# A change to a kernel

A Trainium2 kernel in Tile. Each change is traced through the code before it is run; then its result is given, and at the end why.

## The inputs

From the reference program:

~~~python
D_MODEL = 1024
BATCH = 1
SEQ = 256
DEPTH = 2
N_A_LAYERS = max(1, DEPTH // 2)
N_B_LAYERS = DEPTH - N_A_LAYERS
D_RNN = 1536
N_RNN_BLOCKS = 16
RNN_BLOCK = D_RNN // N_RNN_BLOCKS
CONV_WIDTH = 4
RGLRU_C = 8.0
D_FF = -(-8 * D_MODEL // (3 * 256)) * 256
N_HEADS = 16
N_KV_GROUPS = 4
HEADS_PER_GROUP = N_HEADS // N_KV_GROUPS
D_QK = 96
D_V = 64
ROPE_DIMS = D_QK // 4
ROPE_THETA = 500000.0
CMP_BLOCK = 32
CMP_STRIDE = 16
CMP_HIDDEN = 256
SEL_BLOCK = 64
SEL_TOPK = 8
WINDOW = 512
Q_BLOCK = 128
N_BRANCH = 3
EPS = 1e-6
DEPTH_2 = 1
CHUNK = 64
N_PREV_CHUNKS = 8
BAND = (N_PREV_CHUNKS + 1) * CHUNK
HEAD_DIM = 64
H_A = 8
H_B = 4
V_DIM_B = 2 * HEAD_DIM
W_A = H_A * HEAD_DIM
QK_B = H_B * 2 * HEAD_DIM
W_B = H_B * V_DIM_B
REL_CLIP = 128
N_REL = 2 * REL_CLIP + 1
ROT_DIM = HEAD_DIM // 4
D_FF_2 = 4 * D_MODEL
LN_EPS = 1e-5
RMS_EPS = 1e-5
NEG_INF = -1e30
DEEPNORM_ALPHA = (2.0 * DEPTH_2) ** 0.25
DEEPNORM_BETA = (8.0 * DEPTH_2) ** -0.25
N_GATES = 2
def setup_inputs(seed=0):
    out = dict(first_inputs(seed))
    for name, value in second_inputs(seed + 1).items():
        if name != "x":
            out[name + "_2"] = value
    return out
def setup_inputs(seed=0):
    import zlib
    import numpy as np
    out = dict(_drawn_inputs(seed))
    spreads = {}
    factors = {'norm_g': 3.971,
     'a_conv_b': 3.758,
     'a_b_ra': 8.0,
     'a_b_ix': 8.0,
     'kv_norm_g': 8.0,
     'cmp_pos_k': 8.0,
     'cmp_pos_v': 12.178,
     'b_gate_bias': 52.41,
     'b_gate_2': 6.33,
     'rel_bias_2': 2.995,
     'lambda_q1_2': 8.0,
     'lambda_k1_2': 8.0,
     'lambda_q2_2': 46.568,
     'lambda_k2_2': 36.936,
     'subln_g_2': 5.672,
     'ln1_b_2': 2.708,
     'ln2_b_2': 2.798}
    for name, (base, spread) in spreads.items():
        noise = np.random.default_rng([zlib.crc32(name.encode()), seed]).standard_normal(out[name].shape)
        drawn = base * np.exp(spread * noise) if base else spread * noise
        out[name] = __import__('jax').numpy.asarray(drawn.astype(out[name].dtype))
    for name, factor in factors.items():
        out[name] = (out[name] * factor).astype(out[name].dtype)
    return out
~~~

## The kernel

This version passes the check below. Parts that the changes do not touch are left out, as marked.

~~~python
from contextlib import ExitStack
import numpy as np
import concourse.bass as bass
import concourse.tile as tile
from concourse import mybir
F32 = mybir.dt.float32
F32R = mybir.dt.float32r
I32 = mybir.dt.int32
AF = mybir.ActivationFunctionType
ALU = mybir.AluOpType
AX = mybir.AxisListType
PSUM = bass.MemoryType.PSUM
P = 128
T = 256
DM = 1024
KD = 8
DR = 1536
NR = 12
DFF = 2816
# ... lines 20 to 26 stand in the diff
NEG = -1.0e30
EPS1 = 1e-6
EPS2 = 1e-5
ALPHA = 2.0 ** 0.25
PW = 1024
QK_SCALE = 96.0 ** -0.5
HM = 72
CV = {}
_cv_n = 0
def _cv(name, n):
    global _cv_n
    CV[name] = _cv_n
    _cv_n += n
for _n, _w in (
    ("g00", 8), ("g01", 8), ("g10", 8), ("g11", 8), ("gkv", 8), ("gfin", 8),
    ("l1g", 8), ("l1b", 8), ("l2g", 8), ("l2b", 8),
    ("cw", 48), ("cb", 12), ("bra", 12), ("bix", 12), ("lam", 12),
# ... lines 44 to 49 left out
for _n, _w in (("ident", 128), ("tri", 128), ("cos", 256), ("sin", 256), ("cmk", 32), ("cm01", 32)):
# ... lines 51 to 56 left out
def _proj_cols(base, h0):
    rope = np.concatenate([base + _perm96(h)[1] for h in range(h0, h0 + 4)])
    r0 = np.concatenate([base + _perm96(h)[0] for h in (h0, h0 + 1)])
    r1 = np.concatenate([base + _perm96(h)[0] for h in (h0 + 2, h0 + 3)])
    return rope, r0, r1
def stream_order():
    o = []
    km = lambda n: o.extend([(n, i) for i in range(4)])
    km("win_k")
    o.extend([("win", j) for j in (4, 5, 6, 7, 8, 9, 12, 13)])
    o.extend([("gra", 0), ("gix", 0), ("win", 10), ("win", 11), ("gra", 1), ("gix", 1), ("win", 14), ("win", 15),
              ("gra", 2), ("gix", 2), ("win", 16), ("win", 17), ("gra", 3), ("gix", 3), ("win", 18), ("win", 19),
              ("win", 20), ("win", 21), ("wout", 0), ("wout", 1), ("win", 22), ("win", 23)])
    o.extend([("wout", k) for k in range(2, 12)])
    def ffn(l):
        km(f"gu{l}_k")
        for f in range(2, NF):
            o.extend([(f"gu{l}", f), (f"gu{l}", NF + f)])
            if f >= 3:
                o.append((f"dn{l}", f - 3))
        o.extend([(f"dn{l}", f) for f in range(NF - 3, NF)])
    ffn(0)
    km("kv_k")
    o.append(("kv", "vc1"))
    km("v1")
    o.extend([("kv", n) for n in ("ks_rope", "ks_r0", "ks_r1", "kw_rope", "kw_r0", "kw_r1")])
    o.extend([("w1k", i) for i in range(8)])
    o.extend([("w1v", i) for i in range(4)])
    for g in range(4):
        o.extend([("q", g, n) for n in range(3)])
    o.extend([("wo", k) for k in range(8)])
    ffn(1)
    km("qb_k")
    o.extend([("in2", j) for j in range(16, 20)])
    km("vb")
    o.extend([("in2", j) for j in range(0, 8)])
    km("va")
    o.extend([("in2", 24 + j) for j in range(8)])
    o.extend([("in2", 32), ("wab", 0), ("in2", 33), ("wab", 1)])
    for m in range(2, 8):
        o.extend([("wo2", m - 2), ("in2", 32 + m), ("wab", m)])
    o.extend([("wo2", 6), ("wo2", 7)])
    km("f1_k")
    o.extend([("f1", 4), ("f1", 5)])
# ... lines 101 to 117 stand in the diff
    kv = d["kv_w"]
    kc = _proj_cols(0, 0)
    ks = _proj_cols(640, 0)
    kw = _proj_cols(1280, 0)
    kvc = {
        "kc_rope": kc[0], "kc_r0": kc[1], "kc_r1": kc[2],
        "vc0": 384 + np.arange(128), "vc1": 512 + np.arange(128),
        "ks_rope": ks[0], "ks_r0": ks[1], "ks_r1": ks[2],
        "kw_rope": kw[0], "kw_r0": kw[1], "kw_r1": kw[2],
    }
    wv1 = np.concatenate([kv[:, 1024:1280], kv[:, 1664:1920]], 1)
    wq = d["b_w_q"][0]
    in2 = d["w_in_2"][0]
    pk = np.concatenate([np.arange(32, 96), np.arange(0, 32)])
    w1k = d["cmp_w1_k"].reshape(32, 96, 256)[:, pk, :]
    w1v = d["cmp_w1_v"].reshape(16, 128, 256)
    ar = lambda j: np.arange(j * 128, j * 128 + 128)
    def mo(w, cols):
        k = w.shape[0] // 128
        return w[:, cols].reshape(k, 128, 128).transpose(1, 0, 2).reshape(128, k * 128)
    def kmaj(w, cl, i):
        x = np.concatenate([w[i * 256:(i + 1) * 256, c] for c in cl], 1)
        return x.reshape(2, 128, 512).transpose(1, 0, 2).reshape(128, 1024)
    def band(wb, g):
# ... lines 142 to 144 left out
        return np.concatenate([dn[128 * a:128 * a + 128, 128 * b:128 * b + 128] for b, a in BANDS], 1)
    for idx, key in enumerate(order):
        t = key[0]
        if t == "win_k":
            a = kmaj(w_in, [ar(j) for j in range(4)], key[1])
        elif t == "win":
            a = mo(w_in, ar(key[1]))
        elif t == "gra":
            a = band(d["a_w_ra"][0], key[1])
        elif t == "gix":
            a = band(d["a_w_ix"][0], key[1])
        elif t == "wout":
            a = d["a_w_out"][0][key[1] * 128:(key[1] + 1) * 128]
        elif t in ("gu0_k", "gu1_k"):
            a = kmaj(d["ffn_w_gu"][int(t[2])], [ar(0), ar(NF), ar(1), ar(NF + 1)], key[1])
        elif t in ("gu0", "gu1"):
            a = mo(d["ffn_w_gu"][int(t[2])], ar(key[1]))
        elif t in ("dn0", "dn1"):
            a = d["ffn_w_down"][int(t[2])][key[1] * 128:(key[1] + 1) * 128]
        elif t == "kv_k":
            a = kmaj(kv, [kvc[n] for n in ("kc_rope", "vc0", "kc_r0", "kc_r1")], key[1])
        elif t == "kv":
            a = mo(kv, kvc[key[1]])
        elif t in ("v1", "vb", "va"):
            w = {"v1": wv1, "vb": in2[:, 2560:3072], "va": in2[:, 1024:1536]}[t]
            a = w[key[1] * 256:(key[1] + 1) * 256].reshape(2, 128, 512).transpose(1, 0, 2).reshape(128, 1024)
        elif t == "w1k":
            a = w1k[key[1] * 4:key[1] * 4 + 4].transpose(1, 0, 2).reshape(96, 1024)
        elif t == "w1v":
            a = w1v[key[1] * 4:key[1] * 4 + 4].transpose(1, 0, 2).reshape(128, 1024)
        elif t == "q":
            a = mo(wq, _proj_cols(0, 4 * key[1])[key[2]])
        elif t == "wo":
            a = d["b_w_o"][0][key[1] * 128:(key[1] + 1) * 128]
        elif t == "qb_k":
            a = kmaj(in2, [ar(12 + j) for j in range(4)], key[1])
        elif t == "in2":
            a = mo(in2, ar(key[1]))
        elif t == "wab":
            a = np.concatenate([mo(d["w_branch_a_2"][0], ar(key[1])), mo(d["w_branch_b_2"][0], ar(key[1]))], 1)
        elif t == "wo2":
            a = d["w_out_2"][0][key[1] * 128:(key[1] + 1) * 128]
        elif t == "f1_k":
            a = kmaj(d["w_ff1_2"][0], [ar(j) for j in range(4)], key[1])
        elif t == "f1":
# ... lines 190 to 197 stand in the diff
    return out.reshape(n // 2, P, 2 * PW)
BANDS = ((0, 0), (0, 1), (1, 0), (1, 1), (1, 2), (2, 1), (2, 2))
def pack_small(d):
    cv = np.zeros((P, _cv_n), np.float32)
    def put(name, a):
        a = np.asarray(a, np.float32)
        if a.ndim == 1:
            a = a.reshape(-1, 128).T if a.size >= 128 else a[:, None]
        cv[:a.shape[0], CV[name]:CV[name] + a.shape[1]] = a
    for l in range(2):
        for j in range(2):
            put(f"g{l}{j}", d["norm_g"][l, j])
    put("gkv", d["kv_norm_g"])
# ... lines 211 to 213 left out
    put("l2g", d["ln2_g_2"][0])
    put("l2b", d["ln2_b_2"][0])
    put("cw", d["a_conv_w"][0].reshape(4, 12, 128).transpose(2, 0, 1).reshape(128, 48))
    put("cb", d["a_conv_b"][0])
    put("bra", d["a_b_ra"][0].reshape(-1))
    put("bix", d["a_b_ix"][0].reshape(-1))
# ... lines 220 to 223 left out
    cv[:, CV["tiny"]] = 1e-30
    cv[:, CV["hpi"]] = np.pi / 2
    inv2 = np.float32(500000.0) ** (-np.arange(0, 16, 2, dtype=np.float32) / np.float32(16))
    for u in (0, 64):
        cv[u:u + 8, CV["invf"]] = inv2
        cv[u + 8:u + 16, CV["invf"]] = inv2
        cv[u:u + 8, CV["sgn2"]] = -1.0
        cv[u + 8:u + 16, CV["sgn2"]] = 1.0
    for j in range(4):
        cv[32 * j:32 * j + 32, CV["bmask"] + j] = 0.5
    cb = np.zeros((P, _cb_n), np.float32)
    q = np.arange(128)
    cb[:, CB["ident"]:CB["ident"] + 128] = np.eye(128)
    cb[:, CB["tri"]:CB["tri"] + 128] = np.where(q[None, :] <= q[:, None], 0.0, NEG)
    inv = np.float32(500000.0) ** (-np.arange(12, dtype=np.float32) * np.float32(2) / np.float32(24))
    ang = (np.arange(T, dtype=np.float32)[None, :] * inv[:, None]).astype(np.float64)
    for j in range(4):
# ... lines 241 to 246 left out
        cb[32 * j:32 * j + 32, CB["cos"]:CB["cos"] + T] = c
        cb[32 * j:32 * j + 32, CB["sin"]:CB["sin"] + T] = s
    for qt in range(2):
        ok = (np.arange(NC)[None, :] * 16 + 31) <= (q[:, None] + 128 * qt)
        cb[:, CB["cmk"] + 16 * qt:CB["cmk"] + 16 * qt + NC] = np.where(ok, 0.0, NEG)
        cb[:, CB["cm01"] + 16 * qt:CB["cm01"] + 16 * qt + NC] = np.where(ok, 1.0, 0.0)
    pk = np.concatenate([np.arange(32, 96), np.arange(0, 32)])
    posk = np.ascontiguousarray(d["cmp_pos_k"][:, pk].T)
    posv = np.concatenate([d["cmp_pos_v"].T, d["cmp_pos_v"].T], 0)
    w2k = np.zeros((P, 2, 128), np.float32)
    src = d["cmp_w2_k"].reshape(2, 128, 96).transpose(1, 0, 2)
    w2k[:, :, 0:64] = src[:, :, 32:96]
    w2k[:, :, 96:128] = src[:, :, 0:32]
    w2v = d["cmp_w2_v"].reshape(2, 128, 64).transpose(1, 0, 2)
    wg = d["b_w_q"][0][:, 1536:1584].reshape(8, 128, 48).transpose(1, 0, 2)
    rel = d["rel_bias_2"][0]
    ext = np.concatenate([np.repeat(rel[:, 256:257], 127, 1), rel[:, ::-1]], 1)
    win = np.lib.stride_tricks.sliding_window_view(ext[:, :383], 256, axis=1)
    bias = win[:, ::-1, :].transpose(1, 0, 2)
    lamv = np.broadcast_to(
# ... lines 267 to 273 stand in the diff
    def __init__(self, g):
        self.g = g
        self.done = False
    def step(self):
        if not self.done:
            try:
                next(self.g)
            except StopIteration:
                self.done = True
class _Locks:
    def __init__(self):
        self.n = {}
    def hold(self, name, cap=1, n=1):
        while self.n.get(name, 0) + n > cap:
            yield
        self.n[name] = self.n.get(name, 0) + n
    def drop(self, name, n=1):
        self.n[name] -= n
class Build:
    locks = _Locks
    RAWB = 4
    SPB = 6
    LA = 4
    LAD = 3
    def __init__(self, ctx, tc, aps, dbg=None):
        self.tc = tc
# ... lines 300 to 306 stand in the diff
        self.hi_i = self.lo_i = 0
        self.pool_lo = set()
        self.pos = 0
        self.gens = []
        mk = lambda name, bufs=1, **k: ctx.enter_context(tc.tile_pool(name=name, bufs=bufs, **k))
        self.cp = mk("consts")
        self.wp = mk("weights")
        self.hp = mk("stream")
        self.psp = mk("psum", space=PSUM)
    def dump(self, name, src, rows=None):
        k = "dbg_" + name
        if k in self.ap:
            self.nc.sync.dma_start(self.ap[k], src)
    def spawn(self, g):
        h = _Gen(g)
        self.gens.append(h)
        return h
    def tick(self):
        for h in list(self.gens):
            h.step()
        self.gens = [h for h in self.gens if not h.done]
    def ensure(self, h):
        n = 0
        while not h.done:
            self.tick()
            n += 1
            assert n < 1000, "stuck"
    def _dma_to(self, c):
        n = (len(self.order) + 1) // 2
        while self.dma_i <= min(c, n - 1):
            i = self.dma_i
            t = self.wp.tile([P, 2, PW], F32, tag="raw", name=f"raw{i}", bufs=self.RAWB)
            src = self.ap["ws"][i].rearrange("p (a n) -> p a n", a=2)
            if i < 2:
                c = 4 if i == 0 else 2
                w = 2 * PW // c
                for a in range(c):
                    o = a * w
                    self.nc.sync.dma_start(t.rearrange("p a n -> p (a n)")[:, o:o + w],
                                           self.ap["ws"][i][:, o:o + w])
# ... lines 347 to 350 left out
    def _dims(self, key):
        if key[0] == "w1k":
            return 96, PW
        if key[0] in ("gra", "gix"):
            return P, 896
        return P, PW
    def _hi_to(self, i):
        while self.hi_i <= min(i, len(self.order) - 1):
            j = self.hi_i
            self._dma_to(j // 2)
            r, n = self._dims(self.order[j])
            src = self.raw[j // 2][:r, j & 1, :n]
            hi = self.wp.tile([P, PW], F32R, tag="whi", name=f"whi{j}", bufs=self.SPB)
            for s in self._parts(j, n):
                self.nc.scalar.activation(hi[:r, s], src[:, s], AF.Copy)
            self.sp[j] = hi
            self.hi_i += 1
    def _lo_to(self, i):
        while self.lo_i <= min(i, len(self.order) - 1):
            j = self.lo_i
            self._hi_to(j)
            r, n = self._dims(self.order[j])
# ... lines 373 to 375 left out
            eng = self.nc.gpsimd if self.order[j] in self.pool_lo else self.nc.vector
            for s in self._parts(j, n):
                eng.tensor_tensor(lo[:r, s], src[:, s], hi[:r, s].bitcast(F32), ALU.subtract)
            self.sp[j] = (hi, lo)
            self.lo_i += 1
    def _parts(self, j, n):
        c = 2 if j < 2 else 1
        return [slice(a * n // c, (a + 1) * n // c) for a in range(c)]
    def take(self, key):
        i = self.pos
        assert self.order[i] == key, (self.order[i], key)
        self.pos += 1
        self._dma_to((i + self.LA) // 2 + self.LAD)
        self._hi_to(i + self.LA)
        self._lo_to(i + self.LA - 1)
        return self.sp.pop(i)
    def bank(self, i, cols=512, name="ps"):
        return self.psp.tile([P, cols], F32, tag=f"b{i}", name=f"{name}_b{i}", bufs=1)
    def mm(self, out, lhsT, rhs, start, stop):
        self.nc.tensor.matmul(out, lhsT, rhs, start=start, stop=stop, skip_group_check=True)
    def mm3(self, out, w, a, start, stop):
        (wh, wl), (ah, al) = w, a
        self.mm(out, wh, ah, start, False)
        self.mm(out, wh, al, False, False)
        self.mm(out, wl, ah, False, stop)
    def blk(self, w, b):
        s = slice(b * 128, (b + 1) * 128)
        return w[0][:, s], w[1][:, s]
    def m_outer(self, key, out, act, kn=8, w=None, b0=0):
        if w is None:
            w = self.take(key)
        for k in range(kn):
            self.mm3(out, self.blk(w, b0 + k), act(k), k == 0, k == kn - 1)
            if k % 4 == 3:
                self.tick()
    def k_first(self, name, outs, act):
        for i in range(4):
            w = self.take((name, i))
            for kk in range(2):
                k = 2 * i + kk
                for m in range(4):
                    out, first = outs[m]
                    self.mm3(out, self.blk(w, kk * 4 + m), act(k), first and k == 0, k == 7)
                self.tick()
    def k_outer(self, key, accs, act, first, last):
        w = self.take(key)
        for m in range(8):
            out, st = accs[m]
            self.mm3(out, self.blk(w, m), act, first and st, last)
            if m % 4 == 3:
                self.tick()
    def accs_pairs(self, banks):
        ts = [self.bank(b, name="acc") for b in banks]
        out = []
        for m in range(8):
            out.append((ts[m // 2][:, (m & 1) * T:(m & 1) * T + T], m & 1 == 0))
        return ts, out
    def col(self, name, j=0, n=1, rows=slice(0, P)):
        c = CV[name] + j
        return self.cv[rows, c:c + n]
    def load_consts(self):
        nc, ap = self.nc, self.ap
        cp = self.cp
        self.hT = self.hp.tile([P, KD, T], F32, name="hT")
        for i in range(4):
            nc.scalar.dma_start(self.hT[:, 2 * i:2 * i + 2], ap["x"][:, 2 * i:2 * i + 2])
            if i == 0:
                self.cv = cp.tile([P, _cv_n], F32, name="cv")
                nc.scalar.dma_start(self.cv, ap["cv"])
        self.cb = cp.tile([P, _cb_n], F32, name="cb")
        nc.scalar.dma_start(self.cb, ap["cb"])
        cbs = lambda n, w: self.cb[:, CB[n]:CB[n] + w]
        self.ident = cbs("ident", 128)
# ... lines 449 to 451 left out
    def load_consts2(self):
# ... lines 453 to 458 left out
        tri = self.cb[:, CB["tri"]:CB["tri"] + 128]
# ... lines 460 to 465 left out
    def newton(self, pool, v, n, name):
        nc = self.nc
        t = pool.tile([P, n], F32, tag=f"nw_t{n}", name=name + "_t", bufs=2)
        y = pool.tile([P, n], F32, tag=f"nw_y{n}", name=name + "_y", bufs=2)
        nc.vector.tensor_scalar(t.bitcast(I32), v.bitcast(I32), 1, None, ALU.logical_shift_right)
        nc.vector.tensor_scalar(y.bitcast(I32), t.bitcast(I32), -1, 0x5F3759DF, ALU.mult, ALU.add)
        for _ in range(3):
            nc.vector.tensor_tensor(t, y, y, ALU.mult)
            nc.vector.scalar_tensor_tensor(t, t, -0.5, v, ALU.mult, ALU.mult)
            nc.vector.scalar_tensor_tensor(y, t, 1.5, y, ALU.add, ALU.mult)
        return y
    def colsum(self, ps, c0, s):
        for tt in range(2):
            self.mm(ps[:, c0 + tt:c0 + tt + 1], s[:, tt * 128:(tt + 1) * 128], self.ones[:, 0:1], True, True)
    def diag(self, colt, name):
        out = []
        for tt in range(2):
            dg = self.sm.tile([P, P], F32, tag="diag", name=f"{name}{tt}", bufs=4)
            self.nc.vector.tensor_scalar(dg, self.ident, colt[:, tt:tt + 1], None, ALU.mult)
            out.append(dg)
        return out
    def bcast(self, ps, c0, dgs):
        for tt in range(2):
            self.mm(ps[:, c0 + tt * 128:c0 + tt * 128 + 128], self.ones, dgs[tt], True, True)
    def fold(self, s2, name):
        s = self.sm.tile([P, T], F32, tag="fold", name=name, bufs=2)
        self.nc.gpsimd.tensor_tensor(s, s2[:, 0], s2[:, 1], ALU.add)
        return s
    def rms_stats(self, s, bank, eps, res, name, wait=0):
        nc = self.nc
        for _ in range(wait):
            yield
        ps = self.bank(bank, name=name)
        self.colsum(ps, 0, s)
        v = self.sm.tile([P, 2], F32, tag="var", name=name + "v", bufs=2)
        nc.vector.tensor_scalar(v, ps[:, 0:2], 1.0 / DM, eps, ALU.mult, ALU.add)
        rc = self.newton(self.sm, v, 2, name)
        c = self.sm.tile([P, 2], F32, tag="rcol", name=name + "c", bufs=2)
        nc.vector.tensor_copy(c, rc)
        dgs = self.diag(c, name + "d")
        for _ in range(4):
# ... lines 507 to 510 left out
        r = self.sm.tile([P, T], F32, tag="rrow", name=name + "r", bufs=2)
        nc.scalar.activation(r, ps2[:, 0:T], AF.Copy)
        res["col"], res["row"] = c, r
    def split_act(self, hi, lo, src, g):
        nc = self.nc
        nc.scalar.activation(hi, src, AF.Copy, scale=g)
        nc.vector.scalar_tensor_tensor(lo, src, g, hi.bitcast(F32), ALU.mult, ALU.subtract)
    def act_pair(self, name):
        return [self.hp.tile([P, KD, 258], F32R, tag=t, name=name + t, bufs=1) for t in ("xh", "xl")]
    def residual(self, accs, gname, name, scale_in=None):
        nc = self.nc
        xh, xl = self.act_pair(name)
        tot = self.sm.tile([P, 2, T], F32, tag="sqs", name=name + "s", bufs=1)
        def evac(b):
            if accs is not None and b < 4:
                hs = self.hT[:, 2 * b:2 * b + 2]
                nc.vector.tensor_tensor(hs, accs[b].rearrange("p (a t) -> p a t", a=2), hs, ALU.add)
        evac(0)
        for b in range(4):
            hs = self.hT[:, 2 * b:2 * b + 2]
            if accs is None:
                self._hi_to(b)
            evac(b + 1)
            for k in (2 * b, 2 * b + 1):
                self.split_act(xh[:, k, 0:T], xl[:, k, 0:T], self.hT[:, k], self.col(gname, k))
            if accs is None:
                self._lo_to(b)
            if b == 0:
                nc.scalar.activation(tot, hs, AF.Square)
            else:
                sq = self.sm.tile([P, 2, T], F32, tag="sq", name=f"{name}q{b}", bufs=2)
# ... lines 542 to 546 left out
    def recurrent(self, ctx):
        nc, tc = self.nc, self.tc
        pool = ctx.enter_context(tc.tile_pool(name="rg", bufs=1))
        V = nc.vector
# ... lines 551 to 555 left out
        hst = self.spawn(self.rms_stats(s, 7, EPS1, st, "st0", wait=5))
# ... lines 557 to 587 left out
        def gate_chain(pss, g, hold):
            c0 = 3 * g
            t2 = pool.tile([P, 3, T], F32, tag="t2", name=f"t2_{g}", bufs=4)
# ... lines 591 to 648 left out
        def gates(g, banks):
# ... lines 650 to 653 left out
            for n, half in (("gra", 0), ("gix", 1)):
                w = self.take((n, g))
                for i, (o, k) in enumerate(BANDS):
                    first = i == 0 or BANDS[i - 1][0] != o
                    last = i == 6 or BANDS[i + 1][0] != o
# ... lines 659 to 686 left out
        ts = accs = None
        def out_step(c):
            nonlocal ts, accs
            if ts is None:
                ts, accs = self.accs_pairs((4, 6, 7, 0))
# ... lines 692 to 701 left out
        V = self.nc.vector
# ... lines 703 to 739 left out
    def ffn(self, l, accs_in, gname, ctx, mb, ab):
        nc, tc = self.nc, self.tc
        V = nc.vector
# ... lines 743 to 745 left out
        hst = self.spawn(self.rms_stats(s, mb[3], EPS1, st, f"stf{l}", wait=6))
# ... lines 747 to 749 left out
        a_out, hs = {}, {}
# ... lines 751 to 771 left out
        ts, accs = None, None
        def down(f):
            nonlocal ts, accs
            if ts is None:
                ts, accs = self.accs_pairs(ab)
            self.ensure(hs[f])
            self.k_outer((f"dn{l}", f), accs, a_out.pop(f), f == 0, f == NF - 1)
# ... lines 779 to 788 left out
    def nsa(self, accs_in, ctx):
        nc, tc = self.nc, self.tc
        V = nc.vector
# ... lines 792 to 799 left out
        posk = pool.tile([96, 32], F32, name="posk")
        posv = pool.tile([P, 32], F32, name="posv")
        w2k = pool.tile([P, 2, 128], F32, name="w2k")
        w2v = pool.tile([P, 2, 64], F32, name="w2v")
# ... lines 804 to 812 left out
        hst = self.spawn(self.rms_stats(s, 7, EPS1, st, "stk", wait=6))
# ... lines 814 to 834 left out
        b2 = self.bank(2)
# ... lines 836 to 860 left out
                    t = pool.tile([P, 8, 60], F32, tag="blk", name=f"blk{h}{q}", bufs=2)
# ... lines 862 to 870 left out
                t = pool.tile([P, 8, 60], F32, tag="blk", name=f"blkv{h}", bufs=2)
# ... lines 872 to 918 left out
        for i in range(8):
            w = self.take(("w1k", i))
            for j in range(4):
                l = 4 * i + j
                ws = slice(j * 256, j * 256 + 256)
# ... lines 924 to 933 left out
        for i in range(4):
            w = self.take(("w1v", i))
            for j in range(4):
                l = 4 * i + j
                ws = slice(j * 256, j * 256 + 256)
# ... lines 939 to 1060 left out
        def soft(yb, xb, h):
            g, j = h // 4, h % 4
            sm = pool.tile([P, 2, 384], F32, tag="sm", name=f"sm{h}", bufs=3)
# ... lines 1064 to 1134 left out
        def transp(h):
            self.ensure(hsm[h])
            sm = pts.pop(h)
# ... lines 1138 to 1180 left out
        ts = None
        for kind, i in tail:
# ... lines 1183 to 1188 left out
            else:
                if ts is None:
                    ts, accs = self.accs_pairs((0, 1, 2, 3))
# ... lines 1192 to 1252 left out
        nc.scalar.activation(self.cos2, t, AF.Sin, bias=self.col("hpi"), scale=-1.0)
# ... lines 1254 to 1257 left out
        V = nc.vector
# ... lines 1259 to 1266 left out
    def mixer2(self, accs_in, ctx, keep):
        nc, tc = self.nc, self.tc
        V = nc.vector
# ... lines 1270 to 1287 left out
        hst = self.spawn(self.rms_stats(s, 3, EPS1, st, "stb", wait=6))
# ... lines 1289 to 1297 left out
        b2 = lambda t, r=slice(0, P): t[r].unsqueeze(1).to_broadcast([r.stop - r.start, 2, T])
# ... lines 1299 to 1369 left out
        def soft(ps, mask, name):
            sm = pool.tile([P, 384], F32, tag="sm2", name="sm" + name, bufs=5)
# ... lines 1372 to 1388 left out
        bias = {}
# ... lines 1390 to 1392 left out
                t = pool.tile([P, T], F32, tag="bias", name=f"bias{h}", bufs=2)
# ... lines 1394 to 1404 left out
        def unit_a(h):
# ... lines 1406 to 1410 left out
            sm, mx, sums = soft(ps, bias.pop(h), f"a{h}")
# ... lines 1412 to 1436 left out
            self.mm(o[r, 128:256], va[:, 1, v], pt[:, 256:384], False, True)
            lk.drop("pt")
            yield
            if h % 2:
# ... lines 1441 to 1443 left out
                nc.scalar.activation(oh, o[:, 0:T], AF.Copy)
                V.tensor_tensor(ol, o[:, 0:T], oh.bitcast(F32), ALU.subtract)
                oa[p] = (oh, ol)
                lk.drop("b4")
        def unit_b(h):
            sl = []
            yield from lk.hold("sm", 5, 2)
            for u in range(2):
# ... lines 1452 to 1454 left out
                sl.append(soft(ps, self.mb, f"b{h}{u}"))
# ... lines 1456 to 1459 left out
            (s1, _, d1), (s2, _, d2) = sl
# ... lines 1461 to 1463 left out
            for i, c in ((0, slice(0, 128)), (1, slice(128, 384))):
                V.tensor_scalar(s2[:, c], s2[:, c], d2[:, i:i + 1], None, ALU.mult)
                V.scalar_tensor_tensor(s1[:, c], s1[:, c], d1[:, i:i + 1], s2[:, c], ALU.mult, ALU.add)
            yield from wait(2)
            self.dump(f"w{h}", s1)
            self.dump(f"s2{h}", s2)
            yield from lk.hold("pt", 2)
            yield from lk.hold("b3")
            pt = transposed(s1, f"b{h}")
            lk.drop("b3")
            lk.drop("sm", 2)
# ... lines 1475 to 1478 left out
            v = slice(128 * h, 128 * h + 128)
            self.mm(o[:, 0:128], pt[:, 0:128], vb[:, 0, v], True, True)
            self.mm(o[:, 128:256], pt[:, 128:256], vb[:, 0, v], True, False)
            self.mm(o[:, 128:256], pt[:, 256:384], vb[:, 1, v], False, True)
            lk.drop("pt")
            yield
            on = pool.tile([P, 2, 128], F32, tag="on", name=f"on{h}", bufs=2)
            ss = pool.tile([P, 2], F32, tag="ss", name=f"ss{h}", bufs=2)
            for i in (1, 0):
                nc.scalar.activation(on[:, i], o[:, 128 * i:128 * i + 128], AF.Square, accum_out=ss[:, i:i + 1])
            yield
            V.tensor_scalar(ss, ss, 1.0 / 128, EPS2, ALU.mult, ALU.add)
            r = self.newton(pool, ss, 2, f"nb{h}")
            yield from wait(2)
            for i in range(2):
                nc.scalar.activation(on[:, i], o[:, 128 * i:128 * i + 128], AF.Copy, scale=r[:, i:i + 1])
            lk.drop("b5")
            yield from wait(2)
            self.dump(f"on{h}", on)
            yield from lk.hold("b3")
            ps = self.bank(3, name="obT")
            for i in range(2):
                nc.tensor.transpose(ps[:, 128 * i:128 * i + 128], on[:, i], self.ident)
# ... lines 1502 to 1507 left out
            nc.scalar.activation(ov(oh), src, AF.Copy, scale=sub)
            V.scalar_tensor_tensor(ov(ol), src, sub, ov(oh.bitcast(F32)), ALU.mult, ALU.subtract)
            lk.drop("b3")
            ob[h] = (oh, ol)
        def gate_evac(ps, j):
# ... lines 1513 to 1515 left out
            for a in range(2):
                k = 2 * j + a
                nc.scalar.activation(th[:, k], th[:, k], AF.Tanh, bias=hbg[:, k:k + 1], scale=0.5)
        self.dump("vb", vb)
        self.dump("qb", qb)
        self.dump("kb", kb)
        self.dump("cos2", self.cos2)
        self.dump("sin2", self.sin2)
        self.dump("nlam", self.nlam)
        hu, hgt, hqk, hva = [], [], [], []
        start = lambda u: hu.append(self.spawn(u))
        gbs = {}
        def gate_tile(pos):
# ... lines 1529 to 1532 left out
            if a:
                hgt.append(self.spawn(gate_evac(gbs[0], j)))
# ... lines 1535 to 1540 left out
        hqk.extend(hp[nrope:])
        start(unit_b(2))
        start(unit_a(0))
        hva.append(self.v_proj("va", (6, 7), act, va, st, hst))
        start(unit_a(1))
        start(unit_b(3))
        hres = self.spawn(resid2())
# ... lines 1548 to 1551 left out
        for h in hu + hgt + [hres]:
            self.ensure(h)
        mg, hm = {}, {}
        for p in range(4):
            self.dump(f"oah{p}", oa[p][0].bitcast(F32))
            self.dump(f"obh{p}", ob[p][0].bitcast(F32))
# ... lines 1558 to 1560 left out
        def merge_gen(gs, m):
# ... lines 1562 to 1565 left out
            nc.scalar.activation(tb, tb, AF.Tanh, bias=hbg[:, 8 + m:9 + m], scale=0.5)
            while m not in mps:
                yield
            ps = mps.pop(m)
# ... lines 1570 to 1576 left out
            nc.scalar.activation(h, t[:, 0], AF.Copy)
            yield
            V.tensor_tensor(l, t[:, 0], h.bitcast(F32), ALU.subtract)
            mg[m] = (h, l)
        def merge(m):
            gs = self.bank(2 + 2 * (m & 1), name="gs")
            self.m_outer(("in2", 32 + m), gs[:, 0:T], act)
            hm[m] = self.spawn(merge_gen(gs, m))
            w = self.take(("wab", m))
# ... lines 1586 to 1589 left out
        ts = None
        def out_step(k):
            nonlocal ts, accs
            if ts is None:
                ts, accs = self.accs_pairs((0, 1, 6, 7))
            self.ensure(hm[k])
            self.k_outer(("wo2", k), accs, mg.pop(k), k == 0, k == 7)
        accs = None
# ... lines 1598 to 1604 left out
        return ts
    def ln_stats(self, s1, s2, bank, eps, res, name, wait=0):
        nc = self.nc
        for _ in range(wait):
            yield
        V = nc.vector
        ps = self.bank(bank, name=name)
        self.colsum(ps, 0, s1)
        self.colsum(ps, 2, s2)
        m = self.sm.tile([P, 4], F32, tag="lnm", name=name + "m", bufs=2)
        V.tensor_scalar(m, ps[:, 0:4], 1.0 / DM, None, ALU.mult)
        v = self.sm.tile([P, 2], F32, tag="var", name=name + "v", bufs=2)
        V.tensor_tensor(v, m[:, 0:2], m[:, 0:2], ALU.mult)
        V.tensor_tensor(v, m[:, 2:4], v, ALU.subtract)
        V.tensor_scalar(v, v, 0.0, eps, ALU.max, ALU.add)
        dm = self.diag(m, name + "a")
        r = self.newton(self.sm, v, 2, name)
        dr = self.diag(r, name + "b")
        for _ in range(4 if wait else 0):
            yield
        ps2 = self.bank(bank, name=name)
        self.bcast(ps2, 0, dm)
        self.bcast(ps2, T, dr)
        yield
        o = self.sm2.tile([P, 2, T], F32, tag="lnrow", name=name + "r", bufs=1)
        nc.scalar.activation(o, ps2.rearrange("p (a t) -> p a t", a=2), AF.Copy)
        res["mu"], res["r"] = o[:, 0], o[:, 1]
    def ffn2(self, accs_in, ctx):
        nc, tc = self.nc, self.tc
        V = nc.vector
        pool = ctx.enter_context(tc.tile_pool(name="f2", bufs=1))
        self.sm2 = pool
        ag = pool.tile([P, 16], F32, name="ag")
        V.tensor_scalar(ag, self.col("l1g", 0, 16), ALPHA, None, ALU.mult)
        zh, zl = self.act_pair("z")
        for i, n in enumerate(("l1g", "l1b")):
            c = self.col(n, 0, 8)
            nc.scalar.activation(zh[:, :, 256 + i:257 + i], c.unsqueeze(2), AF.Copy)
            V.tensor_tensor(zl[:, :, 256 + i:257 + i], c.unsqueeze(2), zh[:, :, 256 + i:257 + i].bitcast(F32), ALU.subtract)
        y = self.hT
        s1 = self.sm2.tile([P, 2, T], F32, tag="s1", name="ln1s1", bufs=1)
        s2 = self.sm.tile([P, 2, T], F32, tag="sqs", name="ln1s2", bufs=1)
        def evac(b):
            if b < 4:
                ys = y[:, 2 * b:2 * b + 2]
                V.scalar_tensor_tensor(ys, ys, 2.0 * ALPHA, accs_in[b].rearrange("p (a t) -> p a t", a=2), ALU.mult, ALU.add)
        evac(0)
        for b in range(4):
            ys = y[:, 2 * b:2 * b + 2]
            evac(b + 1)
            for k in (2 * b, 2 * b + 1):
                self.split_act(zh[:, k, 0:T], zl[:, k, 0:T], y[:, k], self.col("l1g", k))
            if b == 0:
                nc.scalar.activation(s2, ys, AF.Square)
            else:
                sq = self.sm.tile([P, 2, T], F32, tag="sq", name=f"l1q{b}", bufs=2)
                nc.scalar.activation(sq, ys, AF.Square)
                nc.gpsimd.tensor_tensor(s1, y[:, 0:2] if b == 1 else s1, ys, ALU.add)
                V.tensor_tensor(s2, s2, sq, ALU.add)
        self.dump("y1", y)
        f1 = self.fold(s1, "l1f1")
        f2 = self.fold(s2, "l1f2")
        act = lambda k: (zh[:, k], zl[:, k])
        st = {}
        hst = self.spawn(self.ln_stats(f1, f2, 0, 4.0 * EPS2, st, "ln1", wait=7))
# ... lines 1670 to 1675 stand in the diff
            gb = pool.tile([P, 2], F32, tag="gb", name=f"gb{f}", bufs=6)
            V.tensor_copy(gb, ps[:, 256:258])
            t = pool.tile([P, T], F32, tag="t", name=f"t{f}", bufs=6)
            V.scalar_tensor_tensor(t, st["mu"], gb[:, 0:1], ps[:, 0:T], ALU.mult, ALU.subtract)
            V.scalar_tensor_tensor(t, t, -1.0, st["r"], ALU.mult, ALU.mult)
# ... lines 1681 to 1690 stand in the diff
            h_out[f] = (h, l)
        for f in range(4):
            hs[f] = self.spawn(chain(fb[f], f))
        def resid():
            while not hst.done:
                yield
            for b in range(4):
                ys = y[:, 2 * b:2 * b + 2]
                bc = lambda t: t.unsqueeze(1).to_broadcast([P, 2, T])
                nc.gpsimd.tensor_tensor(ys, ys, bc(st["mu"]), ALU.subtract)
                yield
                nc.gpsimd.tensor_tensor(ys, ys, bc(st["r"]), ALU.mult)
                yield
# ... lines 1704 to 1781 stand in the diff
            self.sm = top.enter_context(tc.tile_pool(name="sm", bufs=1))
            self._dma_to(0)
            self.load_consts()
            self._dma_to(self.RAWB - 1)
            with ExitStack() as c:
                acc = self.recurrent(c)
            self.cos2 = self.cp.tile([P, T], F32, name="cos2")
            self.sin2 = self.cp.tile([P, T], F32, name="sin2")
            self.nlam = self.cp.tile([P, 1], F32, name="nlam")
            with ExitStack() as c:
                self.load_consts2()
                pl = c.enter_context(tc.tile_pool(name="rp", bufs=1))
                self.lambda2(pl)
                hr = self.spawn(self.rope2(pl))
                acc = self.ffn(0, acc, "g01", c, (0, 1, 2, 3), (4, 5, 6, 7))
                self.ensure(hr)
            with ExitStack() as c:
                acc = self.nsa(acc, c)
            with ExitStack() as c:
                acc = self.ffn(1, acc, "g11", c, (4, 5, 6, 7), (0, 1, 2, 3))
            with ExitStack() as c:
                acc = self.mixer2(acc, c, None)
            with ExitStack() as c:
                self.ffn2(acc, c)
        assert self.pos == len(self.order)
def build(tc, aps):
    with ExitStack() as ctx:
        b = Build(ctx, tc, aps)
        with tc.manual_schedule():
            b.run()
def _arrays(inputs):
    d = {k: np.asarray(v) for k, v in inputs.items()}
    a = pack_small(d)
    a["ws"] = pack_stream(d)
    a["x"] = np.ascontiguousarray(d["x"][0].T.reshape(8, 128, 256).transpose(1, 0, 2))
    return a
def kernel(**inputs):
    import concourse.bacc as bacc
    from concourse.bass_utils import run_bass_kernel_spmd
# ... lines 1821 to 1829 stand in the diff
~~~

## The check

Each version is built for the chip and then run in the instruction-level simulator with its race detector on. The run must end, and the outputs must be finite and agree with the reference within bounds. A version can fail by a data race, a semaphore race, a deadlock, NaN or inf, wrong values, a read of memory that it has not written, or a refusal by the build. The simulator fills memory that was never written with NaN and refuses most reads of bytes that still belong to an earlier tile. Tile gives a tile its slot at its first write; tiles of one tag take their slots in the order in which the code first writes them, while other ready work may be reordered; a deadlock over slots is found when the kernel is built.

## Change 1, to the kernel above

~~~diff
--- before.py
+++ after.py
@@ -20,7 +20,7 @@
 NF = 22
 DFF2 = 4096
 NF2 = 32
-NFK = 8
+NFK = 3
 NH = 16
 NG = 4
 NC = 15
@@ -101,17 +101,10 @@
     for f in range(6, NF2):
         o.append(("f2", f - 6))
         o.append(("f1", f))
-    done = NF2 - 6
-    assert done >= NF2 - NFK
-    return o
-def stream_order2():
-    o = stream_order()
-    cut = [i for i, k in enumerate(o) if k[0] == "f2" and k[1] >= NF2 - NFK]
-    o = [k for i, k in enumerate(o) if i not in set(cut)]
-    o.extend([("f2m", m) for m in range(8)])
+    o.extend([("f2", f) for f in range(NF2 - 6, NF2)])
     return o
 def pack_stream(d):
-    order = stream_order2()
+    order = stream_order()
     n = len(order) + (len(order) & 1)
     out = np.zeros((n // 2, P, 2, PW), np.float32)
     w_in = d["a_w_in"][0]
@@ -190,8 +183,6 @@
             a = mo(d["w_ff1_2"][0], ar(key[1]))
         elif t == "f2":
             a = d["w_ff2_2"][0][key[1] * 128:(key[1] + 1) * 128]
-        elif t == "f2m":
-            a = mo(d["w_ff2_2"][0][(NF2 - NFK) * 128:], ar(key[1]))
         else:
             raise KeyError(key)
         out[idx // 2, :a.shape[0], idx & 1, :a.shape[1]] = a
@@ -267,7 +258,8 @@
         np.concatenate([d["lambda_q1_2"][0], d["lambda_k1_2"][0], d["lambda_q2_2"][0], d["lambda_k2_2"][0]]), (P, 256))
     pos = np.broadcast_to(d["positions_2"].reshape(1, T), (P, T))
     c = np.ascontiguousarray
-    return dict(cv=cv, cb=cb, posk=posk, posv=c(posv), w2k=w2k.reshape(P, 256), w2v=c(w2v).reshape(P, 128),
+    l2rows = np.broadcast_to(np.concatenate([d["ln2_g_2"][0], d["ln2_b_2"][0]]), (P, 2 * DM))
+    return dict(l2rows=c(l2rows), cv=cv, cb=cb, posk=posk, posv=c(posv), w2k=w2k.reshape(P, 256), w2v=c(w2v).reshape(P, 128),
                 wg=c(wg).reshape(P, 384), bias=c(bias).reshape(P, 2048), lamv=c(lamv), pos=c(pos).astype(d["positions_2"].dtype))
 class _Gen:
     __slots__ = ("g", "done")
@@ -300,7 +292,7 @@
         self.nc = tc.nc
         self.ap = aps
         self.dbg = dbg or {}
-        self.order = stream_order2()
+        self.order = stream_order()
         self.raw = {}
         self.sp = {}
         self.dma_i = 0
@@ -1670,6 +1662,8 @@
         fb = [self.bank(b, name="f") for b in (2, 3, 4, 5)]
         self.k_first("f1_k", [(t[:, 0:258], True) for t in fb], act)
         h_out, hs = {}, {}
+        gB = pool.tile([P, 2, DM], F32, name="gB")
+        nc.gpsimd.dma_start(gB, self.ap["l2rows"].rearrange("p (a n) -> p a n", a=2))
         def chain(ps, f):
             while not hst.done:
                 yield
@@ -1681,10 +1675,8 @@
             yield
             nc.scalar.activation(t, t, AF.Relu, bias=gb[:, 1:2])
             nc.scalar.activation(t, t, AF.Square)
-            n = 10 if f < NF2 - NFK else 1
-            tag = "h" if n > 1 else f"h{f}"
-            h = pool.tile([P, T], F32R, tag=tag + "h", name=f"hh{f}", bufs=8 if n > 1 else 1)
-            l = pool.tile([P, T], F32R, tag=tag + "l", name=f"hl{f}", bufs=8 if n > 1 else 1)
+            h = pool.tile([P, T], F32R, tag="hh", name=f"hh{f}", bufs=8)
+            l = pool.tile([P, T], F32R, tag="hl", name=f"hl{f}", bufs=8)
             nc.scalar.activation(h, t, AF.Copy)
             yield
             V.tensor_tensor(l, t, h.bitcast(F32), ALU.subtract)
@@ -1704,78 +1696,80 @@
                 for k in (2 * b, 2 * b + 1):
                     nc.scalar.activation(y[:, k], y[:, k], AF.Identity, bias=ag[:, 8 + k:9 + k], scale=ag[:, k:k + 1])
         hres = self.spawn(resid())
+        ub = [2, 3, 4, 5]
         def up(f):
-            ps = self.bank(6 + (f & 1), name="f")
+            ps = self.bank(ub[f % 4], name="f")
             self.m_outer(("f1", f), ps[:, 0:258], act)
             hs[f] = self.spawn(chain(ps, f))
         up(4)
         up(5)
-        ts, accs = None, None
-        amap = [(0, 0), (0, 1), (1, 0), (1, 1), (2, 0), (3, 0), (4, 0), (5, 0)]
+        acc = None
+        def prod(tt, hf, w, h, first, last):
+            s, c = slice(tt * P, tt * P + P), slice(hf * 512, hf * 512 + 512)
+            o = acc[tt][hf]
+            self.mm(o, h[0][:, s], w[0][:, c], first, False)
+            self.mm(o, h[1][:, s], w[0][:, c], False, False)
+            self.mm(o, h[0][:, s], w[1][:, c], False, last)
         def down(f):
-            nonlocal ts, accs
+            nonlocal acc
             self.ensure(hs[f])
-            if ts is None:
-                ts = [self.bank(b, name="acc") for b in range(6)]
-                accs = [(ts[b][:, h * T:h * T + T], h == 0) for b, h in amap]
-            self.k_outer(("f2", f), accs, h_out.pop(f), f == 0, False)
+            if acc is None:
+                acc = [[self.bank(b, name="acc") for b in bs] for bs in ((0, 1), (6, 7))]
+            w = self.take(("f2", f))
+            h = h_out.pop(f)
+            for tt in range(2):
+                for hf in range(2):
+                    prod(tt, hf, w, h, f == 0, False)
+                self.tick()
+        def add_resid(k):
+            for tt in range(2):
+                o = acc[tt][k // 4][:, (k % 4) * P:(k % 4) * P + P]
+                self.mm(o, y[:, k, tt * P:tt * P + P], self.ident, False, False)
         for f in range(6, NF2):
-            if f - 6 < NF2 - NFK:
-                down(f - 6)
+            down(f - 6)
             up(f)
+            if f == 15:
+                self.ensure(hres)
+                self.dump("ax1", y)
+            if 16 <= f < 24:
+                add_resid(f - 16)
+        for f in range(NF2 - 6, NF2 - NFK):
+            down(f)
+        ws = []
         for f in range(NF2 - NFK, NF2):
             self.ensure(hs[f])
-        self.ensure(hres)
-        self.dump("ax1", y)
-        s1 = self.sm2.tile([P, T], F32, tag="t1", name="t1", bufs=1)
-        s2 = self.sm2.tile([P, T], F32, tag="t2", name="t2", bufs=1)
-        zg = pool.tile([P, KD, T], F32, name="zg")
-        def fin(m0, n):
-            ys = y[:, m0:m0 + n]
-            b = amap[m0][0]
-            V.tensor_tensor(ys, ts[b][:, 0:n * T].rearrange("p (a t) -> p a t", a=n), ys, ALU.add)
-            for m in range(m0, m0 + n):
-                sq = self.sm.tile([P, T], F32, tag="sq", name=f"l2q{m}", bufs=2)
-                nc.scalar.activation(sq, y[:, m], AF.Square)
-                if m == 1:
-                    V.tensor_tensor(s1, y[:, 0], y[:, 1], ALU.add)
-                    V.tensor_tensor(s2, s2, sq, ALU.add)
-                elif m == 0:
-                    V.tensor_copy(s2, sq)
-                else:
-                    V.tensor_tensor(s1, s1, y[:, m], ALU.add)
-                    V.tensor_tensor(s2, s2, sq, ALU.add)
-            yield
-            for m in range(m0, m0 + n):
-                nc.scalar.activation(zg[:, m], y[:, m], AF.Copy, scale=self.col("l2g", m))
-        hf = []
-        for m in range(8):
-            w = self.take(("f2m", m))
-            for i in range(NFK):
-                self.mm3(accs[m][0], self.blk(w, i), h_out[NF2 - NFK + i], False, i == NFK - 1)
-                if i == 3:
+        def norm(tt, bs, hf=None):
+            for i in ((0, 1) if hf is None else (hf,)):
+                V.bn_stats(bs[:, i], acc[tt][i])
+        def finish(tt, bs):
+            mv = pool.tile([P, 2], F32, name=f"mv{tt}")
+            V.bn_aggr(mv, bs)
+            o = pool.tile([P, DM], F32, name=f"o{tt}")
+            ve = pool.tile([P, 1], F32, name=f"ve{tt}")
+            V.tensor_scalar(ve, mv[:, 1:2], EPS2, None, ALU.add)
+            r = self.newton(pool, ve, 1, f"ln2{tt}")
+            for i in range(2):
+                c = slice(512 * i, 512 * i + 512)
+                V.scalar_tensor_tensor(o[:, c], acc[tt][i], mv[:, 0:1], gB[:, 0, c], ALU.subtract, ALU.mult)
+                yield
+            for i in range(2):
+                c = slice(512 * i, 512 * i + 512)
+                V.scalar_tensor_tensor(o[:, c], o[:, c], r, gB[:, 1, c], ALU.mult, ALU.add)
+                nc.sync.dma_start(self.ap["out"][tt * P:tt * P + P, c], o[:, c])
+                yield
+        stats = [pool.tile([P, 2, 6], F32, name=f"bs{tt}") for tt in range(2)]
+        for tt in range(2):
+            for hf in range(2):
+                for i in range(NFK):
+                    f = NF2 - NFK + i
+                    if len(ws) == i:
+                        ws.append(self.take(("f2", f)))
+                    prod(tt, hf, ws[i], h_out[f], False, i == NFK - 1)
                     self.tick()
-            if m >= 4:
-                hf.append(self.spawn(fin(m, 1)))
-            elif m & 1:
-                hf.append(self.spawn(fin(m - 1, 2)))
+                V.bn_stats(stats[tt][:, hf], acc[tt][hf])
+            hf = self.spawn(finish(tt, stats[tt]))
             self.tick()
-        for h in hf:
-            self.ensure(h)
-        st2 = {}
-        for _ in self.ln_stats(s1, s2, 7, EPS2, st2, "ln2"):
-            pass
-        mr = self.sm2.tile([P, T], F32, tag="mr", name="mr", bufs=1)
-        V.scalar_tensor_tensor(mr, st2["mu"], -1.0, st2["r"], ALU.mult, ALU.mult)
-        for b in range(4):
-            c = pool.tile([P, 2, T], F32, tag="fc", name=f"fc{b}", bufs=2)
-            for a in range(2):
-                k = 2 * b + a
-                nc.scalar.activation(c[:, a], mr, AF.Identity, bias=self.col("l2b", k), scale=self.col("l2g", k))
-            zs = zg[:, 2 * b:2 * b + 2]
-            V.tensor_tensor(zs, zs, st2["r"].unsqueeze(1).to_broadcast([P, 2, T]), ALU.mult)
-            (nc.gpsimd if b == 1 else V).tensor_tensor(zs, zs, c, ALU.add)
-            nc.sync.dma_start(self.ap["out"][:, 2 * b:2 * b + 2], zs)
+        self.ensure(hf)
     def run(self):
         nc, tc = self.nc, self.tc
         with ExitStack() as top:
@@ -1821,9 +1815,9 @@
     arrays = _arrays(inputs)
     nc = bacc.Bacc("TRN2", target_bir_lowering=False, num_devices=1)
     aps = {k: nc.dram_tensor(k + "_in", v.shape, mybir.dt.from_np(v.dtype), kind="ExternalInput").ap() for k, v in arrays.items()}
-    aps["out"] = nc.dram_tensor("out_t", (P, KD, T), F32, kind="ExternalOutput").ap()
+    aps["out"] = nc.dram_tensor("out_t", (T, DM), F32, kind="ExternalOutput").ap()
     with tile.TileContext(nc) as tc:
         build(tc, aps)
     r = run_bass_kernel_spmd(nc, [{k + "_in": v for k, v in arrays.items()}], core_ids=[0])
     o = np.asarray(r.results[0]["out_t"])
-    return np.ascontiguousarray(o.transpose(1, 0, 2).reshape(DM, T).T)[None]
+    return o[None]
~~~

### Trace

1. Hunks in order.
 - `NFK = 3`.
 - `stream_order` now ends with `f2` 26..31; `stream_order2` and key `f2m` are gone.
 - `pack_small` adds `l2rows` [128, 2048].
 - `self.order` uses the new list.
 - `gB` [P,2,1024] is loaded by a gpsimd DMA.
 - `chain` puts all `h`, `l` in tags `hh`, `hl` with 8 buffers each.
 - `up` moves from banks 6/7 to `ub = [2, 3, 4, 5]`.
 - `acc` is token-major in banks 0, 1, 6, 7. `add_resid` adds y through the PE.
 - The tail uses `bn_stats`, `bn_aggr`, `newton` and output `(T, DM)`.

2. Stream order. `take` asserts `self.order[i] == key`. After `f1` 4, 5 the list holds (f2 0, f1 6), ..., (f2 25, f1 31), then f2 26..31. The loop calls `down(f - 6)` then `up(f)`: f=6 takes f2 0 and f1 6; f=18 takes f2 12 and f1 18; f=31 takes f2 25 and f1 31. `range(26, 29)` takes 26..28, and the tail takes 29, 30, 31 at tt=0, hf=0 only, because later trips have `len(ws) == 3`. There are 32 f2 entries, where 24 plus 8 stood before. The order closes.

3. Layout of `prod`. `h[0][:, s]` is [128 hidden, 128 tokens] as lhsT, and `w[0][:, c]` is [128 hidden, 512], so the output is [tokens, 512 features], one full 2 KiB bank. `first` is true at f=0 only, on the first of three matmuls, and covers all 512 columns of its own bank. The Trainium skill's PSUM page limits a matmul output to one bank and has a start clear that bank's bits; no other group shares these banks. This closes.

4. `add_resid`. `self.mm(o, y[:, k, ...], self.ident, False, False)` computes y-transposed times identity, [tokens, 128 features], at column `(k % 4) * P` of bank `k // 4`. k runs 0..7 for f=16..23, after `down(0)` at f=6 set the bits. `self.ensure(hres)` at f=15 emits every write of y first. Both operands are F32. Values agree with the removed addition of y.

5. Lifetimes in SBUF. h for f=29, 30, 31 stays live to the end; in the loop about six or seven are live, under 8. The ws weights are three of `SPB = 6` slots. `hh`/`hl` fall from 32 KiB to 16 KiB, and zg, fc, mr, t1, t2 go (about 15 KiB), while gB takes 8 KiB and o0, o1 take 8 KiB. Space shrinks.

6. Tail. `bn_stats` reads one 512-column bank per half; `bn_aggr` gives mean and variance. `ve` adds EPS2 and `newton` returns its reciprocal root. The first `scalar_tensor_tensor` has one PSUM tensor input (acc) and one SBUF input (gB), as the PSUM page asks. The result is (acc − mean)·g, then ·r + b, the LayerNorm with g, b taken from `l2rows`. The last finish is ensured by `self.ensure(hf)`; the first has four yields and gets more ticks than that in tt=1. The DMA rows match `(T, DM)`, and `o[None]` replaces the transpose. This closes.

7. Banks for `acc`. Banks 0, 1, 6, 7 held mixer2's accumulators, read by `evac`, and bank 0 the ln1 statistics. `acc` is made after `self.ensure(hs[0])`, and `chain` begins with `while not hst.done`, so all ln1 uses of bank 0 are emitted earlier. This closes.

8. Banks for `up`. `fb` holds banks 2..5, and `up(4)` now opens `self.bank(ub[0])` = bank 2, `up(5)` bank 3, each with bufs=1. Is `fb[0]` already read when `up(4)` writes? Its readers are in chain(0), which waits for hst. Count the ticks from the spawn with `wait=7`.
 - `k_first` ticks 4 × 2 = 8 times. Steps 1..7 are the waits; step 8 emits colsum, newton and diag, then stops at the first of four yields.
 - Chains 0..3 and resid are spawned.
 - `up(4)`: 24 matmuls into bank 2, with ticks 9 and 10 at k=3 and k=7.
 - `up(5)`: matmuls into bank 3, with ticks 11 and 12. Only step 12 emits `self.bcast(ps2, ...)`.
 - `down(0)`: `ensure` gives step 13, the row copy into `st`; chain(0) then emits `gb` and the `st["mu"]` reads of `fb[0]`.

9. Follow the dependency. The first PE write of `up(4)` needs bank 2, which frees only after chain(0) on VectorE has read `fb[0]`. One of those reads uses `st["mu"]`, which comes from ScalarE's copy of `ps2`, which needs the `bcast` matmuls. Those stand behind `up(4)` and `up(5)` on PE. If PE keeps code order, PE waits on itself. The same cycle exists through bank 3 and `fb[1]`. The replaced code had `up(4)`, `up(5)` on banks 6 and 7, outside `fb`, so it did not wait.

10. Can the order be relaxed? `build` runs under `with tc.manual_schedule():`, whose definition is not printed. Were other ready work allowed past the blocked matmul, `bcast` into bank 0 would be ready and the cycle would dissolve. The code's own `_Locks`, its `wait` counts and its tick placement fit engines that keep code order: for instance `yield from lk.hold("b3")` before each bank 3 tile in unit_b, dropped only after its readers are emitted. That favours the cycle but does not prove it.

11. Steady state of `up`. `up(8)` reuses bank 2 after chain(4), which by then has had several ticks with hst done; `up(6)` and `up(7)` reuse banks 4 and 5 after chains 2 and 3 advanced in the ensure of `down(0)`. Only f=4 and f=5 are exposed.

12. Weighing. Arithmetic, stream order, PSUM bits and space all hold. The one serious fault is the reuse of banks 2 and 3 before the PE work that lets their readers run has been issued. Under code order on PE this is met at build as a slot deadlock, ahead of any value. The doubt is whether the scheduler may lift `bcast` over the blocked matmuls. The forecast is a deadlock, with a pass as the alternative.

Verdict before the run: it deadlocks (chance of passing: 40 in 100).

### Result

The version deadlocked.

~~~text
DeadlockException: Deadlock detected!
Tile f_b2_11101 (needed by I-11106, InstMatmult from kernel.py::387) is waiting for a slot of tag 'b2' of pool 'psum' (bufs=1); all of that tag's slots are held by f_b2_10947.
Tile raw148_11264 (needed by I-11265, InstDMACopy from kernel.py::340) is waiting for a slot of tag 'raw' of pool 'weights' (bufs=4); all of that tag's slots are held by raw144_10865, raw145_10979, raw146_11037, raw147_11131.
If the tiles on a line above must be live at the same time, raise bufs= for their tag or give some of them another tag.
  line 1819, in kernel: with tile.TileContext(nc) as tc:
~~~

## Trying a fix

Steps 8 and 9 found it: `f_b2_11101` is the tile of `up(4)`, and `f_b2_10947`, its holder, is `fb[0]`. The raw148 line likely follows, its casts stuck behind the halted PE. `up(4)` and `up(5)` need banks outside `fb`; 6 and 7 stay idle until `acc`.

~~~diff
--- before.py
+++ after.py
@@ -1699,5 +1699,5 @@
         ub = [2, 3, 4, 5]
         def up(f):
-            ps = self.bank(ub[f % 4], name="f")
+            ps = self.bank(ub[f % 4] if f > 5 else 2 + f, name="f")
             self.m_outer(("f1", f), ps[:, 0:258], act)
             hs[f] = self.spawn(chain(ps, f))
~~~

`up(4)` and `up(5)` now open banks 6 and 7, so PE reaches the `bcast` matmuls. `acc` opens those banks only after `ensure(hs[0])`, by which time chains 4 and 5 have emitted their reads. Banks 2 and 3 return at f=8 and f=9. Tags `t`, `gb` and `hh` keep enough slots. The remaining risk lies in the unrun tail: `bn_stats` on full banks and output values. A pass is likely. Chance of passing: 85 in 100.

The patched version passed the check.

The run confirms that PE gets past `up(4)` and that the tail then passes; it was not run on a chip. The patch cures the fault for the check and adds no wait on `hst`. It gives up part of the bank move: the first products of `acc` in banks 6 and 7 now wait for the reads of chains 4 and 5.

## Why change 1 failed

The message names the held slot: tag `b2` has one, and `fb[0]` holds it. Such a slot frees only when the old tile's readers have run. Those readers must therefore not depend on TensorE work issued behind the new tile's first matmul. Before the change, `self.bank(6 + (f & 1), name="f")` protected these lines, because banks 6 and 7 had been read by `evac` before `ln_stats` was spawned.

On a chip. The build stops while the instructions are being ordered, so no program exists and nothing reaches a chip.

The trace in hindsight. Steps 8 and 9 decided it and hold: the tick count puts `bcast` at step 12, after all matmuls of `up(4)` and `up(5)`, and the readers at step 13.

Step 10 left the order open, since the body of `manual_schedule` is not printed. The result settles it for this case: `bcast` was not lifted over the blocked matmul. The bank 3 cycle of step 9 is not named by the message; the code supports it, and the patched version moves `up(5)` off bank 3 too. The closings of steps 3, 4, 6, 7 and 11 concern code that no run of the failing version reached, as its build stopped. The patched version, which keeps all of it but the banks of `up(4)` and `up(5)`, passed.

To carry over. When a change moves a producer onto a PSUM bank with one slot, count the generator ticks and check that every reader of the old tile can run without TensorE work that is emitted after the new tile's first matmul.
